# A change to a kernel

A Trainium2 kernel in raw Bass. Each change is traced through the code before it is run; then its result is given, and at the end why.

## The inputs

From the reference program:

~~~python
D_MODEL = 1024
BATCH = 1
SEQ = 512
DEPTH = 1
HEAD_DIM = 64
ATTN_PAIRS = ((128, 1), (512, 4), (2048, 16))
ATTN_GROUPS = 3
ATTN_HEADS_PER_GROUP = 8
ATTN_BLOCK = 64
ROPE_THETA = 10000.0
RET_HEADS = 8
RET_QK_DIM = 64
RET_V_DIM = 128
RET_CHUNK = 128
MOE_GROUPS = 8
MOE_EXPERTS_PER_GROUP = 8
MOE_N_EXPERTS = MOE_GROUPS * MOE_EXPERTS_PER_GROUP
MOE_TOP_K = 2
MOE_HIDDEN = 512
MOE_BLOCK = 128
NORM_EPS = 1e-6
ATTN_W = ATTN_GROUPS * ATTN_HEADS_PER_GROUP * HEAD_DIM
ATTN_OUT_W = ATTN_HEADS_PER_GROUP * HEAD_DIM
RET_QK_W = RET_HEADS * RET_QK_DIM
RET_V_W = RET_HEADS * RET_V_DIM
IN_SPLIT_POINTS = (ATTN_W, 2 * ATTN_W, 3 * ATTN_W,
                   3 * ATTN_W + RET_QK_W, 3 * ATTN_W + 2 * RET_QK_W,
                   3 * ATTN_W + 2 * RET_QK_W + RET_V_W,
                   3 * ATTN_W + 2 * RET_QK_W + 2 * RET_V_W)
IN_W = IN_SPLIT_POINTS[-1] + 2 * D_MODEL
DEPTH_2 = 2
MLSTM_HEADS = 4
MLSTM_QK_DIM = 64
MLSTM_V_DIM = 128
MLSTM_CHUNK = 128
def setup_inputs(seed=0):
    out = dict(first_inputs(seed))
    for name, value in second_inputs(seed + 1).items():
        if name != "x":
            out[name + "_2"] = value
    return out
def setup_inputs(seed=0):
    import zlib
    import numpy as np
    out = dict(_drawn_inputs(seed))
    spreads = {}
    factors = {'b_branch_gate': 2.9, 'moe_b_group': 4.155, 'attn_sinks_2': 4.065}
    for name, (base, spread) in spreads.items():
        noise = np.random.default_rng([zlib.crc32(name.encode()), seed]).standard_normal(out[name].shape)
        drawn = base * np.exp(spread * noise) if base else spread * noise
        out[name] = __import__('jax').numpy.asarray(drawn.astype(out[name].dtype))
    for name, factor in factors.items():
        out[name] = (out[name] * factor).astype(out[name].dtype)
    return out
~~~

## The kernel

This version passes the check below. Parts that the changes do not touch are left out, as marked.

~~~python
from contextlib import ExitStack
import numpy as np
import concourse.bass as bass
from concourse import mybir
F32 = mybir.dt.float32
F32R = mybir.dt.float32r
I32 = mybir.dt.int32
U32 = mybir.dt.uint32
ACT = mybir.ActivationFunctionType
ALU = mybir.AluOpType
AX = mybir.AxisListType
P = 128
D = 1024
S = 512
NT = S // P
KC = D // P
BANK = 512
# ... lines 18 to 21 left out
HEADS = 8
DH = 64
# ... lines 24 to 26 left out
DV = 128
STRIP = (2 * NT - 1) * P
EXPERTS = 64
EGROUPS = 8
PER_GROUP = EXPERTS // EGROUPS
HID = 512
FC = HID // P
ARENA = 17024
CAP = 32
# ... lines 36 to 40 left out
MH = 4
CONV = 4
FCONV = 3
# ... lines 44 to 46 left out
FF = 2816
FB = FF // P
# ... lines 49 to 56 left out
def tables():
    p = np.arange(P)[:, None]
    parts = {"ident": np.eye(P)}
# ... lines 60 to 88 left out
class Arena:
    def __init__(self, whole, at=0):
        self.whole, self.at = whole, at
    def __call__(self, *shape):
        n = int(np.prod(shape))
        view = self.whole[:, self.at:self.at + n]
        self.at += n
        assert self.at <= self.whole.shape[1], self.at
        if len(shape) > 1:
            names = "abcd"[:len(shape)]
            view = view.rearrange(f"p ({' '.join(names)}) -> p {' '.join(names)}",
                                  **{x: m for x, m in zip(names, shape)})
        return view
def build(nc, t, const, out):
    ctx = ExitStack()
    with ctx:
        def sb(name, shape, dt=F32):
            return ctx.enter_context(nc.sbuf_tensor(name, shape, dt))
        stage_sems = {}
        def sem(name):
            return ctx.enter_context(nc.semaphore(name))
# ... lines 110 to 139 left out
        STAGE = [
            "pe_chain", "dve_chain", "act_chain", "pool_chain",
            "rows_loaded", "row0_loaded", "more_loaded",
            "sums_ready", "roots_ready", "rows_ready", "turned", "turned_kept", "turned_low", "tile_added",
            "proj_ready", "taken_dve", "taken_act", "roped",
            "scores_ready", "scores_taken", "max_ready", "probs_ready", "probs_turned", "probs_kept",
            "mixed_ready", "mixed_taken", "spilled_out", "spilled_in", "exp_asked", "exp_ready",
            "strip_asked", "strip_ready", "weighted", "moments", "deviation", "gated",
            "biased", "cleared", "logits_ready", "chosen", "ranked", "placed", "table_in",
# ... lines 149 to 155 stand in the diff
        nums = [s.num for s in stage_sems.values()]
        assert nums == list(range(nums[0], nums[0] + len(nums)))
        Z = type("Sems", (), stage_sems)
        with ExitStack() as plain:
            wide = plain.enter_context(nc.sbuf_tensor("wide", [P, 6, UNIT], F32))
        with ExitStack() as plain:
            ring = plain.enter_context(nc.sbuf_tensor("ring", [P, RING, UNIT], F32))
            xn = plain.enter_context(nc.sbuf_tensor("xn", [P, NT, D], F32))
            xnT = plain.enter_context(nc.sbuf_tensor("xnT", [P, KC, S], F32))
            rows = plain.enter_context(nc.sbuf_tensor("rows", [P, 4, D], F32))
            h = plain.enter_context(nc.sbuf_tensor("h", [P, NT, D], F32))
            arena = plain.enter_context(nc.sbuf_tensor("arena", [P, ARENA], F32))
        ring_r = sb("ring_r", [P, RING, UNIT], F32R)
        xn_r = sb("xn_r", [P, NT * D], F32R)
        xnT_r = sb("xnT_r", [P, KC * S], F32R)
        rows_r = sb("rows_r", [P, 4 * D], F32R)
        h_r = sb("h_r", [P, NT * D], F32R)
        arena_r = sb("arena_r", [P, ARENA], F32R)
        cst = sb("cst", [P, KEPT])
        small = sb("small", [P, 512])
        ps = ctx.enter_context(nc.psum_tensor("ps", [P, 8, BANK], F32))
# ... lines 177 to 179 left out
        ident = table("ident")
# ... lines 181 to 206 left out
        current = {"l": None}
        FIRST_LOADS = (12, 12)
        def unit_size(q):
            if current["l"] is not None and q == Q_AKV:
                return KC * AKV
            if current["l"] is not None and q == LAYER_UNITS - 1:
                return (FB - (LAYER_UNITS - 1 - Q_DOWN) * DOWN_BLOCKS) * D
            return UNIT
        def unit_quarter(q, part):
            n = unit_size(q) // 4
            return slice(part * n, (part + 1) * n)
# ... lines 218 to 225 stand in the diff
            else:
                wait_layer_unit(a, q)
# ... lines 228 to 234 stand in the diff
            for part in range(4):
                cols = unit_quarter(q, part)
                pool.wait_ge(half_high, quarter_count(q, part))
                nc.gpsimd.tensor_tensor(ring_r[:, q % 2, cols], ring[:, q % 2, cols], ring_r[:, 2 + q % 2, cols].bitcast(F32),
                                        ALU.subtract).then_inc(half_low, 1)
        def wait_halves(pe, q, part):
            pe.wait_ge(half_low, quarter_count(q, part))
        def halves(q):
            return ring_r[:, 2 + q % 2], ring_r[:, q % 2]
        def chunks_of_unit(q, cols=BANK):
            return [w.rearrange("p (c n) -> p c n", n=cols) for w in halves(q)]
        def passes(xs, ws, weights_left=False):
            pairs = [(xs[0], ws[0]), (xs[1], ws[0]), (xs[0], ws[1])]
            return [(w, x) if weights_left else (x, w) for x, w in pairs]
        def products(bank, xs, ws, weights_left=False, start=True, stop=True):
            for k, (left, right) in enumerate(passes(xs, ws, weights_left)):
                ins = nc.tensor.matmul(bank, left, right, start=(start and k == 0), stop=(stop and k == 2))
            return ins
        def release_unit(pe):
            pe.drain().then_inc(unit_used, 1)
        def norm_dve(v, link, src, row, dst, squares=None, loaded=None, row_loaded=None):
            ss = small[:, 0:NT]
            rstd = small[:, 8:8 + NT]
# ... lines 258 to 270 left out
        def norm_act(a):
            a.wait_ge(Z.sums_ready, 1)
            nc.scalar.activation(small[:, 4:4 + NT], small[:, 0:NT], ACT.Sqrt, bias=table("eps"),
                                 scale=1.0 / D).then_inc(Z.roots_ready, 1)
        def tile_norm_dve(link, src, row, dst, i, base):
            rstd = small[:, base + 8 + i:base + 9 + i]
            link(nc.vector.reciprocal(rstd, small[:, base + 4 + i:base + 5 + i]))
            return nc.vector.scalar_tensor_tensor(out=dst[:, i, :], in0=src[:, i, :], scalar=rstd, in1=row, op0=ALU.mult, op1=ALU.mult)
        BRANCH, NEXT = 0, 12
        def tile_roots_act(a, src, scratch, ready=None):
# ... lines 281 to 286 left out
        def tile_norms_dve(v, link, src, row, dst, row_loaded=None):
# ... lines 288 to 292 left out
        def finish_act(a, src, squares):
            for n in range(2 * NT):
                i, half = n // 2, n % 2
# ... lines 296 to 307 left out
        def turn_pe(pe, src, chunks, ready=None, bank0=0, emptied=None, before=0):
            n = 0
            for i in range(NT):
                if ready is not None:
                    pe.wait_ge(ready, i + 1)
                view = src[:, i, :].rearrange("k (p c) -> k c p", c=chunks)
                for c0 in range(0, chunks, 4):
                    if n >= 4:
                        pe.wait_ge(emptied or Z.turned_kept, before + n - 3)
                    for c in range(4):
                        ins = nc.tensor.transpose(ps[:, bank0 + n % 4, c * P:(c + 1) * P], view[:, c0 + c, :], ident)
                    ins.then_inc(Z.turned, 1)
                    n += 1
        def turn_act(a, dst, chunks, bank0=0, before=0):
            n = 0
            for i in range(NT):
                for c0 in range(0, chunks, 4):
                    a.wait_ge(Z.turned, before + n + 1)
                    nc.scalar.activation(dst[:, c0:c0 + 4, i * P:(i + 1) * P],
                                         ps[:, bank0 + n % 4, :].rearrange("p (c k) -> p c k", c=4),
                                         ACT.Copy).then_inc(Z.turned_kept, 1)
                    n += 1
        def turn_low_dve(v, dst, low, bank0=0, in_place=True):
            n = 0
            for i in range(NT):
                for c0 in range(0, dst.shape[1], 4):
                    v.wait_ge(Z.turned_kept, n + 1)
                    if in_place:
                        v.wait_ge(Z.turned, 2 * i + 2)
                    nc.vector.tensor_tensor(low(slice(c0, c0 + 4), i), ps[:, bank0 + n % 4, :].rearrange("p (c k) -> p c k", c=4),
                                            dst[:, c0:c0 + 4, i * P:(i + 1) * P].bitcast(F32), ALU.subtract).then_inc(Z.turned_low, 1)
                    n += 1
        def xn_low_of(chunks, i):
            return xn_low[:, i, chunks, :]
# ... lines 342 to 344 left out
        xn_low = xn_r.rearrange("p (i c k) -> p i c k", i=NT, c=KC)
        xnT_high = xnT_r.rearrange("p (c t) -> p c t", c=KC)
# ... lines 347 to 374 left out
        def rope(src, tmp, dst, cos, sin, heads, paired=False):
# ... lines 376 to 621 left out
        def log_sigmoid_dve(v, link, x, w, out, done=None):
# ... lines 623 to 759 left out
        def tiles_jobs(u, src, taker, chunks=KC, parts=(0,), cols=BANK):
# ... lines 761 to 910 left out
                nc.tensor.matmul(ps[:, 4 + i % 2, (i // 2) * EXPERTS:(i // 2 + 1) * EXPERTS], table("before"), G.either[:, i, :], start=True, stop=(i == 0))
# ... lines 912 to 1298 left out
        LAYER_UNITS = 24
        UP_PAIRS = 2
        DOWN_BLOCKS = 4
        HIGH_BLOCKS = 4
        assert U_LAYERS % RING == 0 and LAYER_UNITS % RING == 0
        class Y:
# ... lines 1305 to 1307 left out
            mo = lay(NT, MH * DV)
# ... lines 1309 to 1325 left out
            tmp = lay(BANK)
            li, lf = rows[:, 0, 0:S], rows[:, 0, S:]
            b = Arena(arena, phase + 3 * 2 * S)(S)
# ... lines 1329 to 1342 stand in the diff
            assert ff.at <= 16340
            squares = Arena(arena, FB * S)(2, D)
            act_low = Arena(arena_r)(FB, S)
            act_high = Arena(arena_r, FB * S)(HIGH_BLOCKS, S)
            squares_last = Arena(arena)(2, D)
            par = Arena(arena, 16340)
            fconv = par(2 * FB, FCONV)
# ... lines 1350 to 1353 left out
            mnorm = par(MH * DV)
# ... lines 1355 to 1371 left out
        Q_AQ, Q_AKV, Q_QK, Q_MO, Q_MV, Q_OUT, Q_UP, Q_DOWN = 0, 1, 2, 3, 4, 5, 7, 18
# ... lines 1373 to 1383 left out
        def all_rows(c):
            return xnT_high[:, c, :], xn_low[:, :, c, :]
# ... lines 1386 to 1431 left out
        def project_steps():
            W = len(window.chunks) // 2
            first, apart = 5, 8
            chunk = 0
# ... lines 1436 to 1528 left out
        def rope_tile_dve(v, n):
# ... lines 1530 to 1536 left out
            if n < NT:
                dst, tmp, src, heads = Y.rot[:, n % 2], Y.tmp, res, HEADS
            else:
                dst, tmp, src, heads = Y.rotk[:, n % 2], Y.tmp[:, 0:2 * DH], res[:, 0:2 * DH], 2
# ... lines 1541 to 1546 left out
        def conv_dve(v, link, n):
            b = n - 2 * NT
            v.wait_ge(Z.weighted, b + 1)
            acc = Y.qk[:, b]
# ... lines 1551 to 1578 left out
        def project_dve(v, link):
            for what, k in project_steps():
# ... lines 1581 to 1600 left out
                elif what == "a_turn":
                    v.wait_ge(Z.out_kept, k + 1)
                    nc.vector.tensor_tensor(Y.aT[1][:, :, k * P:(k + 1) * P], ps[:, 2 + k % 2, :].rearrange("p (c k) -> p c k", c=4),
                                            Y.aT[0][:, :, k * P:(k + 1) * P].bitcast(F32), ALU.subtract).then_inc(Z.out_low, 1)
        def project_act(a):
            high_act(a, 1)
            for what, k in project_steps():
                if what == "rot":
                    a.wait_ge(Z.turned, k + 1)
                    bank, i = ps[:, 4 + k % 2, :], k % NT
                    if k < NT:
                        nc.scalar.activation(Y.aqT[:, :, i * P:(i + 1) * P], bank.rearrange("p (c k) -> p c k", c=4), ACT.Copy,
                                             scale=DH ** -0.5).then_inc(Z.turned_kept, 1)
                    else:
                        nc.scalar.activation(Y.akT[:, i * P:(i + 1) * P], bank[:, 0:P], ACT.Copy).then_inc(Z.turned_kept, 1)
                elif what == "chunk" and k % KC == KC - 1:
# ... lines 1617 to 1620 left out
                    if q == Q_QK:
                        a.wait_ge(Z.proj_ready, n + 1)
                        nc.scalar.activation(Y.qk[:, i], ps[:, dense_bank(n), :], ACT.Identity, bias=Y.qbias[:, i:i + 1],
                                             scale=Y.qconv[:, i, CONV - 1:CONV]).then_inc(Z.weighted, 1)
                    elif q == Q_MO:
                        a.wait_ge(Z.proj_ready, n + 1)
                        nc.scalar.activation(Y.mo[:, i], ps[:, dense_bank(n), :], ACT.Copy).then_inc(Z.taken_act, 1)
                    elif q == Q_MV:
                        a.wait_ge(Z.proj_ready, n + 1)
# ... lines 1630 to 1635 stand in the diff
                    if n == len(window.chunks) - 1:
                        window_end_act(a)
                elif what == "values" and (2 * k + 2) % window.per_tile == 0:
                    attend_mixed_act(a, window, 2 * k // window.per_tile)
                    if 2 * k + 2 == len(window.chunks):
                        nc.scalar.activation(Y.qk, Y.qk, ACT.Silu)
                elif what == "a_turn":
                    a.wait_ge(Z.out_turned, k + 1)
                    nc.scalar.activation(Y.aT[0][:, :, k * P:(k + 1) * P], ps[:, 2 + k % 2, :].rearrange("p (c k) -> p c k", c=4), ACT.Copy).then_inc(Z.out_kept, 1)
# ... lines 1645 to 1652 left out
        def mlstm_steps():
            def dense(count):
                for _ in range(count):
                    yield "chunk", next(chunks)
            chunks = iter(range(4 * 2 * NT))
# ... lines 1658 to 1663 left out
            for n in range(MH):
# ... lines 1665 to 1673 left out
                yield from dense(2)
                if n:
                    yield "finish", n - 1
                if n + 1 < MH:
                    yield "scores", NT * (n + 1) + 2
# ... lines 1679 to 1691 stand in the diff
        M_TURN_BANK = 7
        def a_product_pe(pe, n, c):
            i, half = n // 2, n % 2
            if c == 0 and n >= 2:
                pe.wait_ge(Z.taken_act, n - 1)
# ... lines 1697 to 1732 stand in the diff
                        pe.wait_ge(Z.turned_low, k)
                    for i in range(NT):
                        ins = nc.tensor.transpose(ps[:, M_TURN_BANK, i * P:(i + 1) * P], Y.mo[:, i, k * DV:(k + 1) * DV], ident)
                    ins.then_inc(Z.turned, 1)
                elif what == "decays":
                    if k:
                        pe.wait_ge(Z.strip_ready, k)
                    nc.tensor.matmul(ps[:, 4, :], spread[0:MH, k, :], Y.top[0:MH, :], start=True, stop=True).then_inc(Z.strip_asked, 1)
                elif what == "scores":
                    n, kt = divmod(k, NT)
                    r = half_of(n)
                    if k >= 2:
                        pe.wait_ge(Z.scores_taken, k - 1)
                    nc.tensor.matmul(ps[:, SCORE_BANKS[k % 2], kt * P:], Y.qk[r, 2 + n // 2, kt * P:(kt + 1) * P], Y.qk[r, n // 2, kt * P:],
                                     start=True, stop=True).then_inc(Z.scores_ready, 1)
                elif what == "values":
                    pe.wait_ge(Z.scores_taken, NT * k + NT)
                    if k:
                        pe.wait_ge(Z.mixed_taken, k)
# ... lines 1752 to 1755 left out
                    ins.then_inc(Z.mixed_ready, 1)
        def mlstm_dve(v, link):
            def diagonal(n):
# ... lines 1759 to 1764 stand in the diff
                    v.wait_ge(Z.strip_ready, n + 1)
                v.wait_ge(Z.scores_ready, k + 1)
                w = Y.w[:, n % 2, kt, kt * P:]
                nc.vector.scalar_tensor_tensor(out=w, in0=ps[:, SCORE_BANKS[k % 2], kt * P:], scalar=DH ** -0.5, in1=w,
                                               op0=ALU.mult, op1=ALU.mult).then_inc(Z.scores_taken, 1)
            def mixed(n):
# ... lines 1771 to 1783 left out
                ins.then_inc(Z.mixed_taken, 1)
                v.wait_ge(Z.mixed_taken, n + 1)
                for i in range(NT):
                    y = Y.y[:, n % 2, i]
                    ins = nc.vector.tensor_tensor_reduce(out=Y.scratch[:, i], in0=y, in1=y, scale=1.0, scalar=0.0, op0=ALU.mult, op1=ALU.add,
                                                         accum_out=head_stats(n, 4)[:, i:i + 1])
# ... lines 1790 to 1797 stand in the diff
                    ins = nc.vector.scalar_tensor_tensor(out=y, in0=Y.y[:, n % 2, i], scalar=head_stats(n, 12)[:, i:i + 1], in1=y,
                                                         op0=ALU.mult, op1=ALU.mult)
                ins.then_inc(Z.head_done, 1)
            for what, k in mlstm_steps():
                if what == "decays":
                    diagonal(k)
                elif what == "scores":
# ... lines 1805 to 1811 stand in the diff
                    finish(k)
            out_dve(v, link)
        def mlstm_act(a):
            nc.scalar.activation(floor, floor, ACT.Exp).then_inc(Z.exp_ready, 1)
            for what, k in mlstm_steps():
                if what == "decays":
                    a.wait_ge(Z.weighted, k + 1)
# ... lines 1819 to 1823 left out
                        if kt < NT - 1:
                            ins = nc.scalar.activation(Y.w[:, k % 2, kt, (kt + 1) * P:], ps[:, 4, (kt + 1) * P:], ACT.Exp, bias=bias)
# ... lines 1826 to 1849 stand in the diff
                keys = [(slice(j * P, (j + 1) * P), j, P) for j in (i - 1, i) if j >= 0]
                res += [(i, slice(4 * g + j0, 4 * g + j0 + 2), keys, P if i == 0 else 0) for j0 in (0, 2) for g in range(2)]
# ... lines 1852 to 1856 left out
        def window_end_dve(v, link):
# ... lines 1858 to 1862 left out
            for i in range(NT):
                v.wait_ge(Z.mixed_taken, i + 1)
                y = Y.res[:, i, 0:BANK].rearrange("p (h d) -> p h d", d=DH)
                nc.vector.tensor_tensor(y, y, e[:, i, :, None].to_broadcast([P, HEADS, DH]), ALU.mult).then_inc(Z.attended, 1)
        def window_sinks_dve(v):
            m = Y.res[:, :, BANK:BANK + HEADS]
            e = window_exp.rearrange("p (i h) -> p i h", i=NT)
            nc.vector.tensor_tensor(e, Y.sinks[:, None, :].to_broadcast([P, NT, HEADS]), m, ALU.subtract).then_inc(Z.exp_asked, 1)
        def window_end_act(a):
# ... lines 1872 to 1966 stand in the diff
        def down_of(b):
            q = Q_DOWN + b // DOWN_BLOCKS
            return q, [w.rearrange("p (b n) -> p b n", n=D)[:, b % DOWN_BLOCKS] for w in halves(q)]
        def down_pe(pe):
            last = (LAYER_UNITS - 1 - Q_DOWN) * DOWN_BLOCKS
            def product(b, i, half):
                _, ws = down_of(b)
# ... lines 1974 to 1976 left out
            for b in range(last):
                wait_halves(pe, down_of(b)[0], b % DOWN_BLOCKS)
                pe.wait_ge(Z.act_low, b + 1)
# ... lines 1980 to 1982 left out
                ins.then_inc(Z.block_used, 1)
                if b % DOWN_BLOCKS == DOWN_BLOCKS - 1:
                    release_unit(pe)
            wait_halves(pe, LAYER_UNITS - 1, 3)
            pe.wait_ge(Z.act_low, FB)
            for i in range(NT):
                for half in range(2):
                    for b in range(last, FB):
                        ins = product(b, i, half)
                    ins.then_inc(Z.proj_ready, 1)
            release_unit(pe)
        def down_split_act(a):
            for b in range(FB):
                if b >= HIGH_BLOCKS:
                    a.wait_ge(Z.block_used, b - HIGH_BLOCKS + 1)
                nc.scalar.activation(Y.act_high[:, b % HIGH_BLOCKS], Y.act[:, b], ACT.Copy).then_inc(Z.act_high, 1)
                if b % DOWN_BLOCKS == DOWN_BLOCKS - 1 and Q_DOWN + b // DOWN_BLOCKS + 1 < LAYER_UNITS:
                    high_act(a, Q_DOWN + b // DOWN_BLOCKS + 1)
        def down_split_dve(v):
            for b in range(FB):
# ... lines 2003 to 2009 stand in the diff
                layer_base[me] = l * STAGES_PER_LAYER
                current["l"] = l
                body(l)
            assert passed[me] == before + STAGES_PER_LAYER
# ... lines 2014 to 2016 left out
        U_ATT, U_REST = 0, 9
# ... lines 2018 to 2049 left out
        def _(pe):
            def nxt():
                next_stage(pe, "pe")
# ... lines 2053 to 2055 left out
            for g in range(GROUPS):
                base = U_ATT + 3 * g
# ... lines 2058 to 2064 left out
            pe.wait_ge(Z.turned_kept, 2 * NT)
# ... lines 2066 to 2075 left out
            pe.wait_ge(Z.turned_low, 2 * NT)
# ... lines 2077 to 2087 left out
            def layer(l):
                turn_pe(pe, xn, KC, Z.rows_ready, emptied=Z.turned_low)
                nxt()
# ... lines 2091 to 2099 stand in the diff
                nxt()
            layer_loop(pe, "pe", layer)
        @block.vector
        def _(v):
            link = Chain(v, Z.dve_chain)
            def nxt():
                next_stage(v, "dve", link)
            norm_dve(v, link, h, rows[:, 0], xn, loaded=x_loaded, row_loaded=first_row_loaded)
            v.wait_ge(Z.rows_ready, NT)
# ... lines 2109 to 2141 left out
            def layer(l):
                tile_norms_dve(v, link, h, rows[:, 0], xn, Z.row0_loaded)
                turn_low_dve(v, xnT_high, xn_low_of)
                nxt()
# ... lines 2146 to 2154 stand in the diff
                finish_dve(v, link, kept_last, rows[:, 3])
                nxt()
            layer_loop(v, "dve", layer)
        @block.gpsimd
        def _(pool):
            def nxt():
                next_stage(pool, "pool")
# ... lines 2162 to 2174 left out
            experts_pool(pool)
            nxt()
            spill_pool(pool)
# ... lines 2178 to 2186 stand in the diff
            layer_loop(pool, "pool", layer)
        @block.scalar
        def _(a):
            link = Chain(a, Z.act_chain)
            def nxt():
                next_stage(a, "act", link)
            a.wait_ge(consts_loaded, 16)
            norm_act(a)
            a.dma_start(rows[:, 1], t["ret_gn_w"].partition_broadcast(P)).then_inc(mixer_rows_loaded, 16)
            a.dma_start(rows[:, 2:4].rearrange("p a n -> p (a n)"), t["b_branch_gate"].partition_broadcast(P)).then_inc(mixer_rows_loaded, 16)
# ... lines 2197 to 2234 left out
            a.wait_ge(Z.rows_ready, NT)
            a.dma_start(normed_rows.rearrange("(i p) d -> p i d", p=P), xn[:, :, :]).then_inc(normed_stored, 16)
# ... lines 2237 to 2250 left out
            def layer(l):
                a.dma_start(rows[:, 0], layer_row("g_pre_mix_2", l).partition_broadcast(P)).then_inc(Z.row0_loaded, 16)
# ... lines 2253 to 2256 left out
                a.sem_inc(rows_sent, 1)
                nxt()
                a.wait_ge(layer_loaded, l * 144 + 144)
# ... lines 2260 to 2269 stand in the diff
                finish_act(a, kept_last, Y.squares_last)
                nxt()
            layer_loop(a, "act", layer)
# ... lines 2273 to 2300 left out
~~~

## The check

Each version is built for the chip and then run in the instruction-level simulator with its race detector on. The run must end, and the outputs must be finite and agree with the reference within bounds. A version can fail by a data race, a semaphore race, a deadlock, NaN or inf, wrong values, a read of memory that it has not written, or a refusal by the build. The simulator fills memory that was never written with NaN and refuses most reads of bytes that still belong to an earlier tile.

## Change 1, to the kernel above

~~~diff
--- before.py
+++ after.py
@@ -149,7 +149,7 @@
             "x_turned",
             "gate_ready", "silu_ready", "up_ready", "hidden_ready",
             "down_ready", "x_kept", "gate_kept", "up_kept", "gate_summed", "up_summed",
-            "act_high", "act_low", "block_used", "gate_turned", "up_turned", "attended", "out_turned", "out_kept", "out_low", "head_done", "y_act", "y_dve", "index_copied", "waits_passed", "pe_passed",
+            "act_high", "act_low", "block_used", "gate_turned", "up_turned", "attended", "out_turned", "out_kept", "out_low", "head_done", "x_low", "ff_ready", "ff_weighted", "ff_taken", "ff_gated", "ff_done", "y_act", "y_dve", "index_copied", "waits_passed", "pe_passed",
         ]
         for name in STAGE:
             stage_sems[name] = sem(name)
@@ -218,8 +218,10 @@
         def quarter_count(q, part):
             n = 4 * q + part + 1
             return n if current["l"] is None else current["l"] * (4 * LAYER_UNITS) + (4 * FIRST_UNITS + n)
-        def high_act(a, q):
-            if current["l"] is None:
+        def high_act(a, q, parts=range(4)):
+            if parts[0]:
+                pass
+            elif current["l"] is None:
                 a.wait_ge(unit_loaded[q % 2], 16 * (q // 2 + 1))
                 if q >= 2:
                     a.wait_ge(unit_used, q - 1)
@@ -228,7 +230,7 @@
                 if q == Q_AKV:
                     a.wait_ge(gates_loaded, current["l"] * 16 + 16)
                 a.wait_ge(unit_used, current["l"] * LAYER_UNITS + (U_LAYERS + q - 1))
-            for part in range(4):
+            for part in parts:
                 cols = unit_quarter(q, part)
                 nc.scalar.activation(ring_r[:, 2 + q % 2, cols], ring[:, q % 2, cols], ACT.Copy).then_inc(half_high, 1)
         def low_pool(pool, q):
@@ -1329,14 +1331,14 @@
             aT = Arena(arena_r, phase)
             aT = (aT(4, S), aT(4, S))
             lay = Arena(aqT_to_av)
-            part = [lay(D), lay(D), lay(D), rows[:, 0]]
+            part = [lay(D), lay(D), lay(D)]
             w = xn.rearrange("p i n -> p (i n)").rearrange("p (x k t) -> p x k t", x=2, k=NT)
             lay = Arena(res.rearrange("p i n -> p (i n)"))
             diag = lay(NT, P)
             scratch = lay(NT, P)
             y = lay(2, NT, DV)
-            mT = Arena(xnT_r)
-            mT = (mT(4, S), mT(4, S))
+            lay = Arena(arena_r)
+            mT = [(rows_r[:, 0:S], rows_r[:, S:2 * S]), (lay(S), lay(S)), (lay(S), lay(S)), (lay(S), lay(S))]
             ff = Arena(arena)
             act = ff(FB, S)
             acc = ff(2, 2, S)
@@ -1630,6 +1632,9 @@
                         nc.scalar.activation(Y.mv[:, i, :, 0:DV], ps[:, dense_bank(n), :].rearrange("p (h d) -> p h d", h=MH), ACT.Copy).then_inc(Z.taken_act, 1)
                     if i == 1 and q + 1 >= 2:
                         high_act(a, q + 1)
+                    if q == Q_MV and i == 1:
+                        a.wait_ge(Z.taken_act, NT)
+                        nc.scalar.activation(Y.mo, Y.mo, ACT.Sigmoid)
                 elif what == "scores":
                     for n in (2 * k, 2 * k + 1):
                         attend_exp_act(a, window, n)
@@ -1679,13 +1684,22 @@
                     yield "scores", NT * (n + 1) + 3
                 yield from dense(1)
             yield "m_turn", MH - 2
-            yield from dense(4)
+            yield from dense(8)
             yield "finish", MH - 1
-            yield from dense(4)
             yield "m_turn", MH - 1
-            for n in range(4 * 2 * NT):
+            assert not list(chunks)
+            for n in range(6):
                 yield "last", n
-            assert not list(chunks)
+            yield "x_turn", 0
+            yield "last", 6
+            yield "last", 7
+            yield "x_turn", 1
+            yield "up_front", 0
+            yield "up_front", 1
+            yield "x_turn", 2
+            yield "up_front", 2
+            yield "up_front", 3
+            yield "x_turn", 3
         def head_stats(n, at):
             at += 192 + 16 * (n % 2)
             return small[:, at:at + NT]
@@ -1697,36 +1711,60 @@
             if n < 2 and half == 0:
                 wait_halves(pe, Q_OUT, c)
             ws = [w.rearrange("p (c n) -> p c n", c=4)[:, c, half * BANK:(half + 1) * BANK] for w in halves(Q_OUT)]
-            ins = products(ps[:, n % 2, :], [x[:, c, i * P:(i + 1) * P] for x in Y.aT], ws, start=(c == 0), stop=(c == 3))
+            ins = products(ps[:, n % 2, :], [x[:, c, i * P:(i + 1) * P] for x in Y.aT], ws, start=(c == 0), stop=(c == 3 and i < NT - 1))
             if c == 3:
-                ins.then_inc(Z.proj_ready, 1)
+                if i < NT - 1:
+                    ins.then_inc(Z.proj_ready, 1)
                 if n == 2 * NT - 1:
                     release_unit(pe)
-        LAST_BANKS = (2, 3, 5, 6)
-        def m_product_pe(pe, n, c):
+        LAST_BANKS = (5, 6, 4, 7, 5, 6, 0, 1)
+        def m_product_pe(pe, n):
             i, half = n // 2, n % 2
-            if c == 0:
-                if n >= 4:
-                    pe.wait_ge(Z.taken_dve, n - 3)
-                else:
-                    pe.wait_ge(Z.scores_taken, NT * MH)
-                    pe.wait_ge(Z.mixed_taken, MH)
             if n == 0:
-                pe.wait_ge(Z.turned_low, c + 1)
-                wait_halves(pe, Q_OUT + 1, c)
-            ws = [w.rearrange("p (c n) -> p c n", c=4)[:, c, half * BANK:(half + 1) * BANK] for w in halves(Q_OUT + 1)]
-            ins = products(ps[:, LAST_BANKS[n % 4], :], [x[:, c, i * P:(i + 1) * P] for x in Y.mT], ws, start=(c == 0), stop=(c == 3))
-            if c == 3:
-                ins.then_inc(Z.proj_ready, 1)
-                if n == 2 * NT - 1:
-                    release_unit(pe)
+                pe.wait_ge(Z.mixed_taken, MH)
+            elif 4 <= n < 6:
+                pe.wait_ge(Z.taken_dve, n - 3)
+            for c in range(4):
+                if n == 0:
+                    pe.wait_ge(Z.turned_low, c + 1)
+                    wait_halves(pe, Q_OUT + 1, c)
+                ws = [w.rearrange("p (c n) -> p c n", c=4)[:, c, half * BANK:(half + 1) * BANK] for w in halves(Q_OUT + 1)]
+                ins = products(ps[:, LAST_BANKS[n], :], [x[:, i * P:(i + 1) * P] for x in Y.mT[c]], ws, start=(c == 0 and i < NT - 1), stop=(c == 3))
+            ins.then_inc(Z.proj_ready, 1)
+            if n == 2 * NT - 1:
+                release_unit(pe)
+        X_BANKS = (2, 3)
+        def x_turn_pe(pe, i):
+            pe.wait_ge(Z.rows_ready, i + 1)
+            view = xn[:, i, :].rearrange("k (p c) -> k c p", c=KC)
+            for half in range(2):
+                if i:
+                    pe.wait_ge(Z.x_low, 2 * i + half - 1)
+                for c in range(4):
+                    ins = nc.tensor.transpose(ps[:, X_BANKS[half], c * P:(c + 1) * P], view[:, 4 * half + c, :], ident)
+                ins.then_inc(Z.x_turned, 1)
+        def x_turn_act(a, i):
+            for half in range(2):
+                a.wait_ge(Z.x_turned, 2 * i + half + 1)
+                nc.scalar.activation(xnT_high[:, 4 * half:4 * half + 4, i * P:(i + 1) * P],
+                                     ps[:, X_BANKS[half], :].rearrange("p (c k) -> p c k", c=4), ACT.Copy).then_inc(Z.x_kept, 1)
+        def x_turn_dve(v, i):
+            for half in range(2):
+                v.wait_ge(Z.x_kept, 2 * i + half + 1)
+                v.wait_ge(Z.x_turned, 2 * i + 2)
+                nc.vector.tensor_tensor(xn_low_of(slice(4 * half, 4 * half + 4), i), ps[:, X_BANKS[half], :].rearrange("p (c k) -> p c k", c=4),
+                                        xnT_high[:, 4 * half:4 * half + 4, i * P:(i + 1) * P].bitcast(F32), ALU.subtract).then_inc(Z.x_low, 1)
         def mlstm_pe(pe):
             spread = table("spread").rearrange("p (h k) -> p h k", h=MH)
             for what, k in mlstm_steps():
                 if what == "chunk":
                     a_product_pe(pe, k // 4, k % 4)
                 elif what == "last":
-                    m_product_pe(pe, k // 4, k % 4)
+                    m_product_pe(pe, k)
+                elif what == "x_turn":
+                    x_turn_pe(pe, k)
+                elif what == "up_front":
+                    up_product_pe(pe, k, 0)
                 elif what == "m_turn":
                     pe.wait_ge(Z.head_done, k + 1)
                     if k:
@@ -1759,6 +1797,8 @@
                 v.wait_ge(Z.strip_asked, n + 1)
                 nc.vector.tensor_tensor(Y.diag, ps[:, 4, :].rearrange("p (i k) -> p i k", i=NT),
                                         table("mask_causal_t")[:, None, :].to_broadcast([P, NT, P]), ALU.add).then_inc(Z.weighted, 1)
+                gate = Y.mo[:, :, n * DV:(n + 1) * DV]
+                link(nc.vector.tensor_tensor(gate, gate, Y.mnorm[:, None, n * DV:(n + 1) * DV].to_broadcast([P, NT, DV]), ALU.mult))
             def weigh(k):
                 n, kt = divmod(k, NT)
                 if kt == 0:
@@ -1790,8 +1830,6 @@
                 ins.then_inc(Z.moments, 1)
             def finish(n):
                 v.wait_ge(Z.deviation, n + 1)
-                if n == 0:
-                    v.wait_ge(Z.gated, 1)
                 link(nc.vector.reciprocal(head_stats(n, 12), head_stats(n, 8)))
                 for i in range(NT):
                     y = Y.mo[:, i, n * DV:(n + 1) * DV]
@@ -1805,7 +1843,7 @@
                     weigh(k)
                 elif what == "m_turn":
                     v.wait_ge(Z.turned_kept, k + 1)
-                    nc.vector.tensor_tensor(Y.mT[1][:, k], ps[:, M_TURN_BANK, :], Y.mT[0][:, k].bitcast(F32), ALU.subtract).then_inc(Z.turned_low, 1)
+                    nc.vector.tensor_tensor(Y.mT[k][1], ps[:, M_TURN_BANK, :], Y.mT[k][0].bitcast(F32), ALU.subtract).then_inc(Z.turned_low, 1)
                 elif what == "values":
                     mixed(k)
                 elif what == "finish":
@@ -1826,24 +1864,17 @@
                     ins.then_inc(Z.strip_ready, 1)
                 elif what == "m_turn":
                     a.wait_ge(Z.turned, k + 1)
-                    nc.scalar.activation(Y.mT[0][:, k], ps[:, M_TURN_BANK, :], ACT.Copy).then_inc(Z.turned_kept, 1)
-                elif what == "chunk" and k % 4 == 3:
+                    nc.scalar.activation(Y.mT[k][0], ps[:, M_TURN_BANK, :], ACT.Copy).then_inc(Z.turned_kept, 1)
+                elif what == "chunk" and k % 4 == 3 and k < 4 * 2 * (NT - 1):
                     n = k // 4
                     a.wait_ge(Z.proj_ready, n + 1)
                     nc.scalar.activation(Y.part[n // 2][:, (n % 2) * BANK:(n % 2 + 1) * BANK], ps[:, n % 2, :], ACT.Copy).then_inc(Z.taken_act, 1)
                 elif what == "values":
-                    if k == 0:
-                        nc.scalar.activation(Y.mo, Y.mo, ACT.Sigmoid).then_inc(Z.silu_ready, 1)
                     a.wait_ge(Z.moments, k + 1)
                     nc.scalar.activation(head_stats(k, 8), head_stats(k, 4), ACT.Sqrt, bias=table("eps"), scale=1.0 / DV).then_inc(Z.deviation, 1)
                     if k == 1:
                         high_act(a, Q_OUT + 1)
             out_act(a)
-        def mlstm_pool(pool):
-            pool.wait_ge(Z.silu_ready, 1)
-            for i in range(NT):
-                ins = nc.gpsimd.tensor_tensor(Y.mo[:, i], Y.mo[:, i], Y.mnorm, ALU.mult)
-            ins.then_inc(Z.gated, 1)
         def window_chunks():
             res = []
             for i in range(NT):
@@ -1872,95 +1903,133 @@
             a.wait_ge(Z.exp_asked, 2)
             nc.scalar.activation(window_exp, window_exp, ACT.Exp).then_inc(Z.exp_ready, 1)
         kept_last = xn
+        ROOTS = [("y", 0), ("h", 0), ("y", 1), ("h", 1), ("y", 2), ("y", 3), ("h", 2), ("h", 3)]
         def out_act(a):
-            count = 0
-            def root(x, i, base):
-                nonlocal count
-                nc.scalar.activation(Y.squares[:, count % 2], x, ACT.Square, accum_out=small[:, base + i:base + i + 1]).then_inc(Z.sums_ready, 1)
-                count += 1
-                a.wait_ge(Z.sums_ready, count)
+            def root(what, i):
+                base = BRANCH if what == "y" else NEXT
+                n = ROOTS.index((what, i))
+                if what == "h":
+                    a.wait_ge(Z.tile_added, i + 1)
+                    x = h[:, i, :]
+                elif i < NT - 1:
+                    a.wait_ge(Z.taken_dve, 2 * i + 2)
+                    x = Y.part[i]
+                else:
+                    a.wait_ge(Z.proj_ready, 4 * NT - 2)
+                    x = ps[:, 0:2, :].rearrange("p b n -> p (b n)")
+                nc.scalar.activation(Y.squares[:, n % 2], x, ACT.Square, accum_out=small[:, base + i:base + i + 1]).then_inc(Z.sums_ready, 1)
+                a.wait_ge(Z.sums_ready, n + 1)
                 nc.scalar.activation(small[:, base + 4 + i:base + 5 + i], small[:, base + i:base + i + 1], ACT.Sqrt, bias=table("eps"),
                                      scale=1.0 / D).then_inc(Z.roots_ready, 1)
-            for i in range(NT):
-                a.wait_ge(Z.taken_dve, 2 * i + 2)
-                root(Y.part[i], i, BRANCH)
-                if i == 1:
-                    high_act(a, Q_UP)
-                if i:
-                    a.wait_ge(Z.tile_added, i)
-                    root(h[:, i - 1, :], i - 1, NEXT)
-            a.wait_ge(Z.tile_added, NT)
-            root(h[:, NT - 1, :], NT - 1, NEXT)
+            root("y", 0)
+            high_act(a, Q_UP, (0, 1))
+            root("h", 0)
+            root("y", 1)
+            high_act(a, Q_UP, (2, 3))
+            root("h", 1)
+            x_turn_act(a, 0)
+            root("y", 2)
+            x_turn_act(a, 1)
+            root("y", 3)
+            root("h", 2)
+            x_turn_act(a, 2)
+            root("h", 3)
+            x_turn_act(a, 3)
         def out_dve(v, link):
-            roots = 0
+            def root(what, i):
+                base = BRANCH if what == "y" else NEXT
+                v.wait_ge(Z.roots_ready, ROOTS.index((what, i)) + 1)
+                rstd = small[:, base + 8 + i:base + 9 + i]
+                link(nc.vector.reciprocal(rstd, small[:, base + 4 + i:base + 5 + i]))
+                return rstd
             def add(i):
                 for half in range(2):
-                    v.wait_ge(Z.proj_ready, 2 * NT + 2 * i + half + 1)
+                    v.wait_ge(Z.proj_ready, 2 * (NT - 1) + 2 * i + half + 1)
                     y = Y.part[i][:, half * BANK:(half + 1) * BANK]
-                    nc.vector.tensor_tensor(y, y, ps[:, LAST_BANKS[(2 * i + half) % 4], :], ALU.add).then_inc(Z.taken_dve, 1)
+                    nc.vector.tensor_tensor(y, y, ps[:, LAST_BANKS[2 * i + half], :], ALU.add).then_inc(Z.taken_dve, 1)
             def branch(i):
-                nonlocal roots
-                roots += 1
-                v.wait_ge(Z.roots_ready, roots)
-                rstd = small[:, BRANCH + 8 + i:BRANCH + 9 + i]
-                link(nc.vector.reciprocal(rstd, small[:, BRANCH + 4 + i:BRANCH + 5 + i]))
-                link(nc.vector.scalar_tensor_tensor(out=Y.part[i], in0=Y.part[i], scalar=rstd, in1=rows[:, 1], op0=ALU.mult, op1=ALU.mult))
-                nc.vector.tensor_tensor(h[:, i, :], h[:, i, :], Y.part[i], ALU.add).then_inc(Z.tile_added, 1)
+                rstd = root("y", i)
+                if i < NT - 1:
+                    src, dst = Y.part[i], Y.part[i]
+                else:
+                    v.wait_ge(Z.proj_ready, 4 * NT - 2)
+                    src, dst = ps[:, 0:2, :].rearrange("p b n -> p (b n)"), rows[:, 0]
+                link(nc.vector.scalar_tensor_tensor(out=dst, in0=src, scalar=rstd, in1=rows[:, 1], op0=ALU.mult, op1=ALU.mult))
+                nc.vector.tensor_tensor(h[:, i, :], h[:, i, :], dst, ALU.add).then_inc(Z.tile_added, 1)
             def following(i):
-                nonlocal roots
-                roots += 1
-                v.wait_ge(Z.roots_ready, roots)
-                tile_norm_dve(link, h, rows[:, 2], xn, i, NEXT)
+                rstd = root("h", i)
+                nc.vector.scalar_tensor_tensor(out=xn[:, i, :], in0=h[:, i, :], scalar=rstd, in1=rows[:, 2], op0=ALU.mult, op1=ALU.mult).then_inc(Z.rows_ready, 1)
             add(0)
-            for i in range(NT):
-                if i + 1 < NT:
-                    add(i + 1)
-                branch(i)
-                if i:
-                    following(i - 1)
-            following(NT - 1)
+            branch(0)
+            add(1)
+            following(0)
+            branch(1)
+            add(2)
+            x_turn_dve(v, 0)
+            following(1)
+            branch(2)
+            x_turn_dve(v, 1)
+            following(2)
+            branch(3)
+            x_turn_dve(v, 2)
+            following(3)
+            x_turn_dve(v, 3)
+        UP_BANKS = (4, 7, 5, 6, 0, 1, 2, 3)
+        def up_product_pe(pe, n, part):
+            j, s_ = divmod(n, 2)
+            q = Q_UP + j // UP_PAIRS
+            ws = [w.rearrange("p (c s b n) -> p c s b n", c=KC, s=2, b=UP_PAIRS) for w in halves(q)]
+            t0, t1 = (0, NT) if part is None else (2 * part, 2 * part + 2)
+            if part == 0:
+                if n == 0:
+                    pe.wait_ge(Z.x_low, 4)
+                pe.wait_ge(Z.taken_dve, (3, 4, 5, 6)[n])
+            elif part == 1:
+                pe.wait_ge(Z.x_low, 8)
+            elif n < 6:
+                pe.wait_ge(Z.tile_added, NT)
+            elif n >= 8:
+                pe.wait_ge(Z.ff_taken, n - 7)
+            for c in range(KC):
+                if j % UP_PAIRS == 0 and s_ == 0 and c % 2 == 0 and part != 1:
+                    wait_halves(pe, q, c // 2)
+                xs = [xnT_high[:, c, t0 * P:t1 * P], xn_low[:, t0:t1, c, :]]
+                ins = products(ps[:, UP_BANKS[n % 8], t0 * P:t1 * P], xs, [w[:, c, s_, j % UP_PAIRS, :] for w in ws], weights_left=True,
+                               start=(c == 0), stop=(c == KC - 1))
+            if part != 0:
+                ins.then_inc(Z.ff_ready, 1)
         def up_pe(pe):
-            for j in range(FB):
-                q = Q_UP + j // UP_PAIRS
-                ws = [w.rearrange("p (c s b n) -> p c s b n", c=KC, s=2, b=UP_PAIRS) for w in halves(q)]
-                for s_ in range(2):
-                    n = 2 * j + s_
-                    if n >= 8:
-                        pe.wait_ge(Z.taken_dve, n - 7)
-                    for c in range(KC):
-                        if j % UP_PAIRS == 0 and s_ == 0 and c % 2 == 0:
-                            wait_halves(pe, q, c // 2)
-                        ins = products(ps[:, n % 8, :], all_rows(c), [w[:, c, s_, j % UP_PAIRS, :] for w in ws], weights_left=True,
-                                       start=(c == 0), stop=(c == KC - 1))
-                    ins.then_inc(Z.proj_ready, 1)
-                if j % UP_PAIRS == UP_PAIRS - 1:
+            for n in range(2 * FB):
+                up_product_pe(pe, n, 1 if n < 2 * UP_PAIRS else None)
+                if n % (2 * UP_PAIRS) == 2 * UP_PAIRS - 1:
                     release_unit(pe)
         def up_dve(v, link):
             for j in range(FB):
                 for s_ in range(2):
                     n = 2 * j + s_
+                    bank = ps[:, UP_BANKS[n % 8]]
                     acc = Y.acc[:, j % 2, s_]
                     taps = Y.fconv[:, s_ * FB + j]
-                    v.wait_ge(Z.weighted, n + 1)
-                    link(nc.vector.scalar_tensor_tensor(out=acc[:, 1:], in0=ps[:, n % 8, 0:S - 1], scalar=taps[:, 1:2], in1=acc[:, 1:],
+                    v.wait_ge(Z.ff_weighted, n + 1)
+                    link(nc.vector.scalar_tensor_tensor(out=acc[:, 1:], in0=bank[:, 0:S - 1], scalar=taps[:, 1:2], in1=acc[:, 1:],
                                                         op0=ALU.mult, op1=ALU.add))
-                    nc.vector.scalar_tensor_tensor(out=acc[:, 2:], in0=ps[:, n % 8, 0:S - 2], scalar=taps[:, 0:1], in1=acc[:, 2:],
-                                                   op0=ALU.mult, op1=ALU.add).then_inc(Z.taken_dve, 1)
-                v.wait_ge(Z.taken_dve, 2 * j + 2)
-                v.wait_ge(Z.gated, j + 1)
-                nc.vector.tensor_tensor(Y.act[:, j], Y.act[:, j], Y.acc[:, j % 2, 1], ALU.mult).then_inc(Z.rows_ready, 1)
+                    nc.vector.scalar_tensor_tensor(out=acc[:, 2:], in0=bank[:, 0:S - 2], scalar=taps[:, 0:1], in1=acc[:, 2:],
+                                                   op0=ALU.mult, op1=ALU.add).then_inc(Z.ff_taken, 1)
+                v.wait_ge(Z.ff_taken, 2 * j + 2)
+                v.wait_ge(Z.ff_gated, j + 1)
+                nc.vector.tensor_tensor(Y.act[:, j], Y.act[:, j], Y.acc[:, j % 2, 1], ALU.mult).then_inc(Z.ff_done, 1)
         def up_act(a):
             def newest(n):
                 j, s_ = divmod(n, 2)
-                a.wait_ge(Z.proj_ready, n + 1)
+                a.wait_ge(Z.ff_ready, n + 1)
                 if j >= 2:
-                    a.wait_ge(Z.rows_ready, j - 1)
-                nc.scalar.activation(Y.acc[:, j % 2, s_], ps[:, n % 8, :], ACT.Copy, scale=Y.fconv[:, s_ * FB + j, FCONV - 1:FCONV]).then_inc(Z.weighted, 1)
+                    a.wait_ge(Z.ff_done, j - 1)
+                nc.scalar.activation(Y.acc[:, j % 2, s_], ps[:, UP_BANKS[n % 8], :], ACT.Copy, scale=Y.fconv[:, s_ * FB + j, FCONV - 1:FCONV]).then_inc(Z.ff_weighted, 1)
             for j in range(FB):
                 newest(2 * j)
                 newest(2 * j + 1)
-                a.wait_ge(Z.taken_dve, 2 * j + 1)
-                nc.scalar.activation(Y.act[:, j], Y.acc[:, j % 2, 0], ACT.Silu).then_inc(Z.gated, 1)
+                a.wait_ge(Z.ff_taken, 2 * j + 1)
+                nc.scalar.activation(Y.act[:, j], Y.acc[:, j % 2, 0], ACT.Silu).then_inc(Z.ff_gated, 1)
                 q = Q_UP + j // UP_PAIRS
                 if j % UP_PAIRS == 0 and Q_UP + 2 <= q + 1:
                     high_act(a, q + 1)
@@ -2003,7 +2072,7 @@
                 v.wait_ge(Z.act_high, b + 1)
                 nc.vector.tensor_tensor(Y.act_low[:, b], Y.act[:, b], Y.act_high[:, b % HIGH_BLOCKS].bitcast(F32),
                                         ALU.subtract).then_inc(Z.act_low, 1)
-        STAGES_PER_LAYER = 6
+        STAGES_PER_LAYER = 4
         def layer_loop(eng, me, body):
             before = passed[me]
             with eng.Fori(0, LAYERS) as l:
@@ -2091,9 +2160,6 @@
                 project_pe(pe)
                 nxt()
                 mlstm_pe(pe)
-                nxt()
-                turn_pe(pe, xn, KC, emptied=Z.turned_low)
-                nxt()
                 up_pe(pe)
                 nxt()
                 down_pe(pe)
@@ -2146,9 +2212,6 @@
                 project_dve(v, link)
                 nxt()
                 mlstm_dve(v, link)
-                nxt()
-                turn_low_dve(v, xnT_high, xn_low_of)
-                nxt()
                 up_dve(v, link)
                 nxt()
                 down_split_dve(v)
@@ -2178,9 +2241,7 @@
             nxt()
             nxt()
             def layer(l):
-                for units in ((0,), (1, 2, 3, 4, 5), (6, 7), (), range(8, Q_DOWN + 1), range(Q_DOWN + 1, LAYER_UNITS)):
-                    if 6 in units:
-                        mlstm_pool(pool)
+                for units in ((0,), (1, 2, 3, 4, 5), range(6, Q_DOWN + 1), range(Q_DOWN + 1, LAYER_UNITS)):
                     for q in units:
                         low_pool(pool, q)
                     nxt()
@@ -2260,10 +2321,7 @@
                 project_act(a)
                 nxt()
                 mlstm_act(a)
-                nxt()
-                turn_act(a, xnT_high, KC)
-                nxt()
-                high_act(a, 8)
+                high_act(a, Q_UP + 1)
                 up_act(a)
                 nxt()
                 down_split_act(a)
~~~

### Trace

1. Inventory of hunks.
- STAGE gains `x_low`, `ff_ready`, `ff_weighted`, `ff_taken`, `ff_gated` and `ff_done`.
- `high_act` takes `parts`.
- `Y.part` loses its fourth slot. `mT` moves from `xnT_r` to `rows_r[:, 0:2S]` and arena 0..3072.
- The sigmoid of `Y.mo` moves to the project stage. The `mnorm` product moves from Pool to DVE.
- `mlstm_steps` gets a new tail. `LAST_BANKS` changes, and tile 3 accumulates over banks 0 and 1.
- `x_turn` (banks 2, 3, `x_turned`, `x_kept`, `x_low`) and `up_front` are added. Root order, `add` counts and `up_*` semaphores and banks change.
- Stages per layer go from 6 to 4, and the Pool unit lists are regrouped.

2. `high_act(a, Q_UP, (0, 1))` has `parts[0]` = 0, so it waits for the load and for `unit_used` at base+6 (units 0..5). Unit 5 is released at a-product n=7, before any "last" step. `(2, 3)` skips those waits, which were already met on the same engine. Quarter counts are absolute, and Pool `range(6, 19)` follows the ACT order 6, 7, 8, ..., 18. `high_act(a, Q_UP + 1)` needs seven releases; the seventh is at last 7.

3. Where does `mT` land? `mT[0]` is 1024 columns of `rows[:, 0]`, which also hold `li`, `lf`. The old `part[3]` wrote there later, after the loop. Whether a later decay reads `li` is in omitted lines. The printed decay matmul reads `Y.top`. `mT[1..3]` take arena 0..3072, and the layout there is omitted too. The printed m_turn 2 and 3 come after the loop, where all score matmuls have been issued. ACT writes only after `turned`, which PE raises later in program order, and the Trainium skill (TensorE page) states that matmuls complete in program order. So PE readers of old data that come earlier are finished. The position of m_turn 0 and 1 is not printed.

4. Sigmoid: at Q_MV, i=1, ACT waits `taken_act` ≥ 4. The visible increments in order are four from Q_MO, then MV. The four copies come earlier on this same engine, so there is no deadlock and the read of `Y.mo` follows them. Lines 1617 to 1620 are not shown. The next use is in the next stage.

5. The gate product in `diagonal(n)` touches head n's columns and is closed by `link`. `finish(n)` comes later on DVE, so the removed `gated` wait has nothing left to guard. `silu_ready` goes with `mlstm_pool`. Both `Y.mo` and `Y.mnorm` are SBUF operands legal for DVE, starting at partition 0.

6. `proj_ready`: a-products n=0..5 give 6, and last 0..7 give 7..14. `add(0)` waits 7 and 8, `add(2)` waits 11 and 12, tile 3 waits 4*4-2 = 14. `taken_act` reaches 6 from chunks k<24. a-product 6 asks 5 and 7 asks 6, which matches.

7. Does the accumulation survive? a-products 6 and 7 start banks 0 and 1, and last 6 and 7 use start=False. Between them PE writes bank 7 (m_turn 3), banks 5, 6, 4, 7, 5, 6 (last 0..5) and banks 2, 3 (x_turn 0). No start touches banks 0 or 1, so the written bits stay set over 128 partitions and 512 columns, and the sum adds.

8. Are the banks of last 0..3 free? Bank 7: n=0 waits `turned_low` 4, which follows the ACT read. Bank 4: values 3 waited `scores_taken` 16. DVE's kt=0 weigh waits `strip_ready` 4, and ACT waited `weighted` 4, so both bank 4 readers are done. Banks 5 and 6: `mixed_taken` 4 together with scores taken. Last 4 and 5 wait `taken_dve` 1 and 2, which are the reads of banks 5 and 6.

9. Deadlock walk.
- DVE: add0, branch0, add1, following0, branch1, add2, x0, following1, branch2, x1, following2, branch3, x2, following3, x3.
- ACT: y0, h0, y1, h1, x0, y2, x1, y3, h2, x2, h3, x3, matching `ROOTS`.
- PE x_turn 0 needs `rows_ready` 1. ACT x0 follows, then DVE x0.
- y2 needs `taken_dve` 6, given before DVE x0. x_turn 1 needs `rows_ready` 2 from following1, after x0. y3 needs 14, given by PE before x_turn 1.
- h2 needs `tile_added` 3, given before DVE x1.
- up_front 0 needs `x_low` 4 and the unit 7 quarters. ACT made quarters 2, 3 after y1.
- x_turn 2 needs `rows_ready` 3, after x1. h3 needs branch3, which precedes DVE x2. x_turn 3 needs following3, after x2. No cycle forms.

10. Banks 2 and 3 in x_turn: i=1 waits `x_low` 1 then 2, and i=3 waits 5 then 6. Each `x_low` follows the ACT copy through `x_kept`. In-place `xn_low` for tile i waits `x_turned` 2i+2, so both halves have been transposed out of tile i. `following(0)` overwrites `Y.w` in `xn`, after `proj_ready` increments that come later on PE than values 3.

11. Tile 3: ACT squares banks 0 and 1, then DVE `branch(3)` reads them after root 6, so no two engines share a bank. Its destination `rows[:, 0]` holds `mT[0]`, whose last reader is last 7, and count 14 covers that.

12. up_front writes columns 0:256 of banks 4, 7, 5, 6 with `taken_dve` 3, 4, 5, 6, exactly the `add` reads. Does part 1's start spoil part 0? Part 1 clears bits of the whole bank but, by the Trainium skill's PSUM page, not data. Part 0 was complete, and nobody adds to it again. Columns 256:512 are overwritten and then accumulated. Tiles 2 and 3 are written while part 0 reads only tiles 0 and 1, so these are disjoint.

13. up_pe: n=0..3 wait `x_low` 8 and release unit 7 at n=3. n=4, 5 use banks 0, 1 after `tile_added` 4. n=6, 7 use banks 2, 3 after the earlier `x_low` 8. n=8 waits `ff_taken` 1 for bank 4, and n=43 waits 36, the taker of n=35. `acc` shares 11264..13312 with `squares`, which only ACT wrote. `act[0]` over `mT` is written after `ff_ready` 1, behind `x_low` 8, hence after all DVE work.

14. Renamed semaphores: old `proj_ready`, `weighted`, `taken_dve`, `rows_ready` and `gated` in up code all became `ff_*`, so counts of the merged stage do not mix. Each has one incrementing engine. Stage calls: each engine drops two, and Pool's tuple has four groups. The sync engine's block is not shown.

15. Weighing: no fault follows from the printed lines. The riskiest new access is the split accumulation over banks 0 and 1 and their reuse, closed by `proj_ready` 14 and `tile_added` NT. Left over are the unseen contents of arena 0..3072 and of `rows[:, 0]` when `mT[0]` and `mT[1]` are written. The forecast is a pass.

Verdict before the run: it passes the check (chance of passing: 79 in 100).

### Result

The version passed the check. It also gave the right result on a Trainium2 chip.

## Why change 1 passed

A near version failed with a data race:

~~~text
RaceCondition: Single-core race (core 0)
READ(arena) without proper synchronization with prior op WRITE(arena) which is Activation instruction #749, but this READ is only synchronized with Activation instructions through #747.
Prior Instruction I-12584 : ACT Activation wait:S[proj_ready]>=18 out=[dt.float32@arena_set+5648:[[17024, 128], [1, 512]]] in=[dt.float32@ps_set+3584:[[4096, 128], [1, 512]], 0, 1, 0] func=ActivationFunctionType.Copy  update:S[taken_act]++1
Current Instruction I-12600 : ACT Activation out=[dt.float32@arena_set+4112:[[17024, 128], [1, 2048]]] in=[dt.float32@arena_set+4112:[[17024, 128], [1, 2048]], 0, 1, 0] func=ActivationFunctionType.Sigmoid 
~~~

From that version to this one:

~~~diff
--- before.py
+++ after.py
@@ -1634,4 +1634,5 @@
                         high_act(a, q + 1)
                     if q == Q_MV and i == 1:
+                        a.wait_ge(Z.taken_act, NT)
                         nc.scalar.activation(Y.mo, Y.mo, ACT.Sigmoid)
                 elif what == "scores":
~~~

The place that could most easily break is the sigmoid moved into the project stage. It reads all of `Y.mo` shortly after ScalarE copies fill it. `a.wait_ge(Z.taken_act, NT)` holds it back: the four Q_MO copies each increment `taken_act`, so a value of 4 means they have completed.

The near version lacks only that line. Its message names the pair: I-12584, the Copy that writes 512 elements at arena offset 5648 and increments `taken_act`, and I-12600, the Sigmoid over 2048 elements at 4112. The difference, 1536, is three tiles of 512, so the missed write is the tile i=3 of `Y.mo`. The Sigmoid was synchronized only through Activation #747, while that Copy is #749.

The deciding rule comes from the message: a ScalarE write earlier in program order does not order a later ScalarE read. The Trainium skill's VectorE page supports it with a measured case, a stale ScalarE accumulator output used as the next operation's scale. No chip run of this Copy and Sigmoid pair without the wait is shown.

Before the change the sigmoid stood in `mlstm_act` at `values` 0, beyond the `nxt()` that ends the project stage; the body of that stage boundary is not printed.

The trace in hindsight. The forecast was right. Step 4 decides the case: it gives the right threshold, 4, and the right four Q_MO copies, but a wrong reason. "The four copies come earlier on this same engine, so there is no deadlock and the read of `Y.mo` follows them" is false in its second half as an inference from program order: the near version has the same program order and races. The order comes from the wait on their increments. Step 15 then ranked the accumulation in banks 0 and 1 as riskiest and left this read out. The recounts in steps 6, 8, 12 and 13 hold. Step 3 left the arena layout and the positions of m_turn 0 and 1 open, and steps 4 and 14 left unseen lines; the pass, with the right result on the chip, settles those doubts for this version.

To carry over. When a ScalarE operation is moved next to the ScalarE copies that fill its input, check for a wait that covers the last copy, or an explicit drain, and count which copies a wait's threshold covers; program order on the engine does not close the read.
